# A change to a kernel

A Trainium2 kernel in raw Bass. Each change is traced through the code before it is run; then its result is given, and at the end why.

## The inputs

From the reference program:

~~~python
D_MODEL = 1024
BATCH = 1
SEQ = 512
DEPTH = 1
HEAD_DIM = 64
A_Q_HEADS = 8
A_KV_HEADS = 2
A_GROUP = A_Q_HEADS // A_KV_HEADS
B_GROUPS = ((128, 1), (512, 4), (2048, 16))
B_HEADS_PER_GROUP = 4
B_HEADS = B_HEADS_PER_GROUP * len(B_GROUPS)
GRID_W = 64
ROPE_THETA = 10000.0
Q_BLOCK = 128
N_EXPERTS = 16
EXPERT_FF = 1024
EC_CAPACITY_FACTOR = 2
NORM_EPS = 1e-6
NEG_INF = -1e30
A_Q_W = A_Q_HEADS * HEAD_DIM
A_KV_W = A_KV_HEADS * HEAD_DIM
B_W = B_HEADS * HEAD_DIM
B_OUT_W = B_HEADS_PER_GROUP * HEAD_DIM
N_IN = A_Q_W + 2 * A_KV_W + 3 * B_W + 2 * D_MODEL
kernel_name = "hybrid_gqa2drope_dilated_alibi_ecmoe"
_drawn_inputs = setup_inputs
def setup_inputs(seed: int = 0) -> dict:
    key = jax.random.key(seed)
    ks = jax.random.split(key, 16)
    f32 = jnp.float32
    nrm = lambda k, shape, fan_in: jax.random.normal(k, shape, f32) * (fan_in ** -0.5)
    gain = lambda k, shape: 1.0 + 0.02 * jax.random.normal(k, shape, f32)
    return {
        "x": jax.random.normal(ks[0], (BATCH, SEQ, D_MODEL), f32),
        "norm1_g": gain(ks[1], (DEPTH, D_MODEL)),
        "w_in": nrm(ks[2], (DEPTH, D_MODEL, N_IN), D_MODEL),
        "b_gates": 0.1 * jax.random.normal(ks[3], (DEPTH, 2 * D_MODEL), f32),
        "q_norm_g": gain(ks[4], (DEPTH, HEAD_DIM)),
        "k_norm_g": gain(ks[5], (DEPTH, HEAD_DIM)),
        "w_o_a": nrm(ks[6], (DEPTH, A_Q_W, D_MODEL), A_Q_W),
        "w_o_b": nrm(ks[7], (DEPTH, B_OUT_W, D_MODEL), B_OUT_W),
        "w_out": nrm(ks[8], (DEPTH, D_MODEL, D_MODEL), D_MODEL),
        "norm2_g": gain(ks[9], (DEPTH, D_MODEL)),
        "w_router": nrm(ks[10], (DEPTH, D_MODEL, N_EXPERTS), D_MODEL),
        "w_gate": nrm(ks[11], (DEPTH, N_EXPERTS, D_MODEL, EXPERT_FF), D_MODEL),
        "w_up": nrm(ks[12], (DEPTH, N_EXPERTS, D_MODEL, EXPERT_FF), D_MODEL),
        "w_down": nrm(ks[13], (DEPTH, N_EXPERTS, EXPERT_FF, D_MODEL), EXPERT_FF),
        "normf_g": gain(ks[14], (D_MODEL,)),
    }
def setup_inputs(seed=0):
    import zlib
    import numpy as np
    out = dict(_drawn_inputs(seed))
    spreads = {}
    factors = {'norm1_g': 7.175,
     'b_gates': 7.675,
     'q_norm_g': 8.0,
     'k_norm_g': 8.0,
     'norm2_g': 3.278,
     'normf_g': 2.876}
    for name, (base, spread) in spreads.items():
        noise = np.random.default_rng([zlib.crc32(name.encode()), seed]).standard_normal(out[name].shape)
        drawn = base * np.exp(spread * noise) if base else spread * noise
        out[name] = __import__('jax').numpy.asarray(drawn.astype(out[name].dtype))
    for name, factor in factors.items():
        out[name] = (out[name] * factor).astype(out[name].dtype)
    return out
~~~

## The kernel

This version passes the check below. Parts that the changes do not touch are left out, as marked.

~~~python
import math
from contextlib import ExitStack
import numpy as np
import concourse.bass as bass
from concourse import mybir
ALU = mybir.AluOpType
ACT = mybir.ActivationFunctionType
F32 = mybir.dt.float32
F32R = mybir.dt.float32r
AX = mybir.AxisListType.X
P = 128
SEQ = 512
D = 1024
NT = SEQ // P
KC = D // P
HD = 64
A_HEADS, A_KV = 8, 2
# ... lines 18 to 22 left out
NE = 16
FF = 1024
CAP = 2 * SEQ // NE
# ... lines 26 to 42 left out
SCALE = HD ** -0.5
SLOPES = [2.0 ** (-8.0 * (i + 1) / B_HEADS) for i in range(B_HEADS)]
# ... lines 45 to 52 left out
def encoder_block(nc, x, norm1_g, w_in, b_gates, q_norm_g, k_norm_g, w_o_a, w_o_b, w_out, norm2_g,
                  w_router, w_gate, w_up, w_down, normf_g, identity, rope, distance, slots, out):
    strips = strips_in_order()
    at = {s: n for n, s in enumerate(strips)}
# ... lines 57 to 60 left out
    x_t = x[0].rearrange("(i c) d -> i c d", c=NT)
# ... lines 62 to 64 left out
    def sb(name, shape, kib, dt=F32):
        return nc.alloc_sbuf_tensor_at(name, [P] + shape, dt, offset=base + int(kib * KIB))
# ... lines 67 to 76 left out
    ident = sb("ident", [P], 104)
    small = sb("small", [256], 104.5)
    rope_t = sb("rope_t", [2, 2, NT, HD], 105.5)
    W0 = 111.5
# ... lines 81 to 83 left out
    rope_in = sb("rope_in", [2, NT, HD], W0 + 16)
    t1 = sb("t1", [A_HEADS + A_KV, HD], W0 + 16)
    t2 = sb("t2", [A_HEADS + A_KV, HD], W0 + 18.5)
    pT = sb("pT", [2, NT, SEQ], W0)
    probs_a = [sb(f"probs_a{i}", [SEQ], W0 + 16 + 2 * i) for i in range(3)]
    probs_b = [sb(f"probs_b{i}", [SEQ + 2 * P], W0 + at_) for i, at_ in enumerate((16, 19, 56))]
    vB = sb("vB", [NT, B_W], W0 + 22)
    vA = sb("vA", [NT, A_KV_W], W0 + 34)
    qA = sb("qA", [A_HEADS, SEQ], W0 + 36, F32R)
# ... lines 93 to 100 stand in the diff
    kB = sb("kB", [2, NG, 2, SEQ], W0 + 72, F32R)
    qB_next = sb("qB_next", [2, SEQ], 105.5, F32R)
    stage_e = sb("stage_e", [2, SEQ], W0 + 60)
    m_a = sb("m_a", [SEQ], W0 + 48)
    m_b = sb("m_b", [SEQ], W0 + 50)
    mT_hi = sb("mT_hi", [KC, SEQ], W0 + 64, F32R)
    mT_lo = sb("mT_lo", [KC, SEQ], W0 + 80, F32R)
    x2 = sb("x2", [NT, D], 80)
    out_hi = sb("out_hi", [HALF_OUT, KC, P], W0, F32R)
# ... lines 110 to 112 left out
    LANES = 32 + NE
# ... lines 114 to 125 left out
    other = sb("other", [CAP], 100)
# ... lines 127 to 134 left out
    HALF = KC // 2
# ... lines 136 to 171 left out
    with ExitStack() as ctx:
        def sem(name):
            return ctx.enter_context(nc.semaphore(name))
        psum = ctx.enter_context(nc.psum_tensor("psum", [P, 8, 512], F32))
        bank = [psum[:, i, :] for i in range(8)]
# ... lines 177 to 182 left out
        tp = bank[4:8]
        ident_in = sem("ident_in")
        ones_set = sem("ones_set")
        g1_in = sem("g1_in")
        g1_spread = sem("g1_spread")
# ... lines 188 to 194 stand in the diff
        w_hi_done = sem("w_hi_done")
        neg_half_set = sem("neg_half_set")
        sumsq_done = sem("sumsq_done")
        ms_done = sem("ms_done")
# ... lines 199 to 203 left out
        proj_done = sem("proj_done")
        proj_read_act = sem("proj_read_act")
        proj_read_dve = sem("proj_read_dve")
        dve_step = sem("dve_step")
        first_gates_open = sem("first_gates_open")
# ... lines 209 to 217 stand in the diff
        probs_normed = sem("probs_normed")
        probs_turned = sem("probs_turned")
        pT_done = sem("pT_done")
        pv_done = sem("pv_done")
# ... lines 222 to 302 left out
        NA = A_HEADS * NT
        RES0 = g_at[("res", 0, 0)]
        N_COL = 2 * NG * 2
        N_TOK = 4 * NT
        def raw_home(n):
            kind, i = strips[n][0:2]
# ... lines 309 to 354 left out
        def wait_part_in(eng, m):
            if m % 2 and not parted(m // 2):
                return
            own = [n for n in tenants[place_of(m)] if n <= m and (n % 2 == 0 or parted(n // 2))]
# ... lines 359 to 367 stand in the diff
            if hp and g == 0:
                return qB_next[:, hh, :]
            if hp and g == 1:
                return (oT_hi, oT_lo)[hh][:, OA + 1, :]
            return qB[:, g, hh, :]
# ... lines 373 to 381 left out
        def wait_sum(eng, c, f):
            eng.wait_ge(scattered, 8 * (PAIRS - 1) + LAST_PIECES.index((c, f)) + 1)
# ... lines 384 to 388 left out
        def wait_split(eng, n):
            eng.wait_ge(w_split, n + 1)
# ... lines 391 to 400 left out
        def wait_used(eng, n):
            kind, i = strips[n][0:2]
            if kind in "av":
                eng.wait_ge(proj_done, g_at[("tok", kind, (i >= 2) * 2 if kind == "a" else (i >= 4) * 4, NT - 1)] + 1)
            elif kind in "qk":
                eng.wait_ge(proj_done, g_at[("col",) + strips[n]] + 1)
            elif kind == "wo":
                eng.wait_ge(branch_done, 2 * (i + 1))
            else:
                eng.wait_ge(proj_done, g_at[("gate", i, int(kind == "gb"))] + 1)
        block = ctx.enter_context(nc.Block())
        @block.sync
        def _(sp):
            def load_x(c):
                sp.dma_start(x_in[:, c, :], x_t[:, c, :]).then_inc(x_tile_in[c], 16)
            def load_strip(n):
                s = strips[n]
                home, before = raw_home(n), before_in_home(n)
                if before is not None:
                    wait_split(sp, before)
                raw = first_raw[:, home - RING] if home >= RING else w_raw[:, home]
                done = w_raw_in[home]
                if s[0] == "wo":
                    cols = slice(P * s[1], P * (s[1] + 1))
                    sp.dma_start(raw[:, 0:OA, :], w_oa_k[:, :, cols]).then_inc(done, 16)
                    sp.dma_start(raw[:, OA:OA + OB, :], w_ob_k[:, :, cols]).then_inc(done, 16)
                    return
                if s[0] == "out":
                    sp.dma_start(raw, w_out_k[:, :, P * s[1]:P * (s[1] + 1)]).then_inc(done, 16)
# ... lines 430 to 436 left out
                sp.dma_start(raw, w_in_k[:, :, col:col + P]).then_inc(done, 16)
# ... lines 438 to 441 left out
            def load_part(m):
                n = PART * D
                place = place_of(m)
                wait_place_free(sp, m)
                sp.dma_start(wslot[place][:, :, :].rearrange("p k n -> p (k n)"),
                             rows_of(m // 2)[:, n * (m % 2):n * (m % 2) + n]).then_inc(w_slot_in[place], 16)
            def load_half(half):
# ... lines 449 to 452 left out
                wait_place_free(sp, 2 * half)
                wait_place_free(sp, 2 * half + 1)
                place = place_of(2 * half)
                sp.dma_start(wide_slot[place // 2][:, :], rows_of(half)).then_inc(w_slot_in[place], 16)
            load_x(0)
            for n in range(len(strips)):
# ... lines 459 to 462 left out
                if strips[n] == ("wo", 2):
                    sp.wait_ge(pv_done, OA + OB)
                    load_part(0)
                    load_part(2)
# ... lines 467 to 473 stand in the diff
            load_half(2)
            sp.wait_ge(m_lo_done, KC)
            load_part(6)
            load_part(8)
            wait_split(sp, len(strips) - 1)
            load_part(9)
            load_part(10)
            sp.wait_ge(proj_done, len(groups))
# ... lines 482 to 485 left out
            for n, (c, f) in enumerate(OUT_PIECES):
                cols = slice(SEQ * f, SEQ * f + SEQ)
                if (c, f) in GAINED:
                    sp.wait_ge(fin_act_done, GAINED.index((c, f)) + 1)
                else:
                    sp.wait_ge(fin_done, FINISHED.index((c, f)) + 1)
                sp.dma_start(out_t[:, c, cols], fin[:, c, cols]).then_inc(out_written, 16)
            sp.wait_ge(out_written, 16 * 2 * NT)
        @block.gpsimd
        def _(pool):
# ... lines 496 to 498 left out
            def power(sums, into, n, width, counted, done, first):
                pool.tensor_scalar(into, sums, 1.0 / width, EPS, ALU.mult, ALU.add).then_inc(counted, 1)
                pool.wait_ge(counted, first + 1)
                pool.tensor_tensor(into, into, neg_half[:, 0:n], ALU.pow).then_inc(done, 1)
            def power_of_means(c, i):
                first, second = (ssq_half[:, 2 * c + f:2 * c + f + 1] for f in range(2))
                pool.wait_ge(ssq3, 2 * i + 2)
                pool.tensor_scalar(rstd[:, c:c + 1], second, first, EPS, ALU.add, ALU.add).then_inc(ssq3_summed, 1)
# ... lines 507 to 530 left out
            for n, (c, h) in enumerate(LOW_BY_POOL):
                pool.wait_ge(xn_copied, n + 1)
                cols = slice(SEQ * h, SEQ * h + SEQ)
                pool.tensor_tensor(xn_lo[:, c, cols], xn_raw[n % 2][:, :], xn_hi[:, c, cols].bitcast(F32),
                                   ALU.subtract).then_inc(xn_lo_pool, 1)
# ... lines 536 to 540 left out
        def _(act_):
            act_.dma_start(ident[:, :], identity).then_inc(ident_in, 16)
            act_.dma_start(g1_row[0:1, :], norm1_g).then_inc(g1_in, 16)
            def square_x(c):
                act_.wait_ge(x_tile_in[c], 16)
# ... lines 546 to 549 left out
            def high_hT(c):
                act_.wait_ge(x_turned, c + 1)
                act_.activation(hT_hi[:, :, P * c:P * c + P], turned_two[c % 2], ACT.Copy).then_inc(hT_hi_done, 1)
            def split_hi(n):
# ... lines 554 to 561 left out
                act_.activation(hi, raw, ACT.Copy).then_inc(w_hi_done, 1)
# ... lines 563 to 569 left out
            for dst, src in ((gq, q_norm_g), (gk, k_norm_g)):
                act_.dma_start(dst[:, :], src[0].partition_broadcast(P)).then_inc(rope_parts_in, 16)
# ... lines 572 to 585 left out
            def read_tok(kind, p, c):
                n = g_at[("tok", kind, p, c)]
                src = bank[bank_of[n]][:, 0:P * (2 if (kind, p) in (("a", 0), ("v", 4)) else 4)]
                act_.wait_ge(proj_done, n + 1)
                if kind == "v":
                    width = src.shape[1]
                    act_.activation(vB[:, c, P * p:P * p + width], src, ACT.Copy).then_inc(proj_read_act, 1)
                elif p == 0:
                    act_.activation(zA[:, c, 0:4, :], src.rearrange("p (h d) -> p h d", d=HD),
                                    ACT.Copy).then_inc(proj_read_act, 1)
# ... lines 596 to 613 stand in the diff
                for n in then:
# ... lines 615 to 626 stand in the diff
                act_.activation(probs_of(u)[:, 0:width], src, ACT.Exp, bias=column(nmax, u),
                                scale=1.0 if u < NA else -1.0,
                                accum_out=column(rsum, u)).then_inc(exp_done, 1)
            def read_probs(u):
                head, c = divmod(u, NT)
                cols = slice(P * c, P * c + P)
# ... lines 633 to 641 left out
            def read_o(i):
                act_.wait_ge(pv_done, i + 1)
                act_.activation(oT_hi[:, i, :], tp[2][:, :], ACT.Copy).then_inc(o_hi_done, 1)
            def high_col(g, hh):
                _, kind, grp, hp = col_groups[g]
                act_.wait_ge(proj_done, N_TOK + g + 1)
                src = bank[bank_of[N_TOK + g]]
                half = slice(HD * hh, HD * hh + HD)
                other = slice(HD - HD * hh, 2 * HD - HD * hh)
                if kind == "q":
                    last = act_.activation(q_of(hp, hh, grp)[half, :], src[half, :], ACT.Copy,
                                           scale=SCALE / SLOPES[2 * hp + hh])
                else:
                    act_.activation(kB[half, hh, grp, 0, :], src[half, :], ACT.Copy)
                    last = act_.activation(kB[other, hh, grp, 1, :], src[half, :], ACT.Copy)
                last.then_inc(col_hi_done, 1)
            for u in range(NA + 4):
                if u < NA:
# ... lines 660 to 665 stand in the diff
                    filled = filled_at(A_FILL, g)
                    if u == filled + 2:
                        high_col(g, 0)
                    if u == filled + 3:
                        high_col(g, 1)
                    if u == filled + 4 and g < 2 * KC // RING:
                        split_hi(at[col_groups[g][1:]] + RING)
# ... lines 673 to 676 left out
            for hp in range(2):
                first, end = NA + 2 * NT * hp, NA + 2 * NT * (hp + 1)
# ... lines 679 to 684 left out
                for u in range(first, end + 2):
# ... lines 686 to 700 left out
                    for g in range(2) if hp else ():
                        if u == first + filled_at(B_FILL[1], g) + 2:
                            n = g_at[("gate", 0, g)]
                            act_.wait_ge(proj_done, n + 1)
# ... lines 705 to 713 left out
            for j in range(KC):
# ... lines 715 to 717 left out
                for b in range(2) if j else ():
                    n = g_at[("gate", j, b)]
                    act_.wait_ge(proj_done, n + 1)
# ... lines 721 to 729 left out
                act_.activation(mT_hi[:, j, :], m_a[:, :], ACT.Copy).then_inc(m_hi_done, 1)
            for n in range(len(strips) - RING, len(strips)):
                split_hi(n)
            def square_x2(n, c, p, cols, into):
# ... lines 734 to 736 left out
                act_.activation(squares2[:, cols], x2[:, c, cols], ACT.Square, accum_out=into).then_inc(sumsq2, 1)
# ... lines 738 to 754 left out
            def high_xn(c):
                act_.wait_ge(rstd2, c + 1)
                act_.activation(xn_hi[:, c, :].rearrange("p (h k i) -> p h k i", h=2, k=HALF),
                                x2[:, c, :].rearrange("p (h i k) -> p h k i", h=2, k=HALF), ACT.Copy,
                                scale=rstd[:, c:c + 1]).then_inc(xn_hi_done, 1)
# ... lines 760 to 771 left out
            for n, (c, h) in enumerate(LOW_BY_POOL):
# ... lines 773 to 778 left out
                act_.activation(xn_raw[n % 2][:, :].rearrange("p (k i) -> p k i", k=HALF),
                                x2[:, c, cols].rearrange("p (i k) -> p k i", k=HALF), ACT.Copy,
                                scale=rstd[:, c:c + 1]).then_inc(xn_copied, 1)
# ... lines 782 to 806 left out
            def high_y(p, e):
                wait_part_used(act_, part_at(p, w_down, 1, e, HALF - 1))
                if p and e == 0:
                    act_.wait_ge(added, 8 * p)
                for f in range(2):
                    act_.activation(y_hi[CAP * e:CAP * e + CAP, SEQ * f:SEQ * f + SEQ],
                                    bank[4 + e][CAP * f:CAP * f + CAP, :], ACT.Copy).then_inc(y_hi_done, 1)
# ... lines 814 to 816 left out
            for p in range(PAIRS):
                if p == PAIRS - 1:
                    act_.wait_ge(give_turned, PAIRS)
                    act_.dma_start(gf[0:1, :], normf_g).then_inc(gf_in, 16)
                    act_.activation(ident_r[:, :], ident[:, :], ACT.Copy).then_inc(ident_r_done, 1)
# ... lines 822 to 824 left out
                    for f in range(2):
                        act_.activation(gf[:, SEQ * f:SEQ * f + SEQ], bank[2 + f][:, :], ACT.Copy).then_inc(gf_done, 1)
# ... lines 827 to 839 left out
            for n, (c, f) in enumerate(SQUARED):
                wait_sum(act_, c, f)
                if (c, f) in GAINED:
                    act_.wait_ge(gained, GAINED.index((c, f)) + 1)
# ... lines 844 to 847 left out
            for n, (c, f) in enumerate(GAINED):
                act_.wait_ge(rstd3, SUM_TILES.index(c) + 1)
                cols = slice(SEQ * f, SEQ * f + SEQ)
                act_.activation(fin[:, c, cols], fin[:, c, cols], ACT.Copy, scale=rstd[:, c:c + 1]).then_inc(fin_act_done, 1)
        @block.tensor
        def _(pe):
# ... lines 854 to 868 left out
            def pp_take(n):
                before = [m for m in range(n) if bank_of[m] == bank_of[n]]
                if before:
                    m = before[-1]
                    if by_act[m]:
                        pe.wait_ge(proj_read_act, sum(by_act[:m + 1]))
                    else:
                        pe.wait_ge(proj_read_dve, m + 1 - sum(by_act[:m + 1]))
            def res_steps(p, c, k0, k1, parts_done=None):
                n, (first, width) = g_at[("res", p, c)], res_part(p, c)
                if k0 == 0:
                    wait_split(pe, at[("out", first + width - 1)])
                    pp_take(n)
                parts = (out_hi, out_lo) if p == 0 else (w_hi, w_lo)
                some = slice(first % HALF_OUT, first % HALF_OUT + width)
                cols = slice(P * c, P * c + P)
                for k in range(k0, k1):
                    if parts_done is not None:
                        pe.wait_ge(parts_done, k + 1)
                    mm = split_product(bank[bank_of[n]][:, 0:width * P], k, KC, [t[:, k, cols] for t in (mT_hi, mT_lo)],
# ... lines 889 to 903 stand in the diff
                    wait_split(pe, n0)
                    pp_take(n)
                for k in range(k0, k1):
                    mm = split_product(bank[bank_of[n]], k, KC, [w[:, k, :] for w in parts_of(n0)[1:]],
                                       [t[:, k, :] for t in (hT_hi, hT_lo)])
                if k1 == KC:
                    mm.then_inc(proj_done, 1)
            def col_group(group, n0):
                col_steps(group, n0, 0, KC)
            def fill(plan, i, todo, lead=0):
# ... lines 914 to 930 stand in the diff
                into = bank[bank_of[n]][:, 0:2 * P]
                pe.wait_ge(w_hi_done, s + 2)
                pe.wait_ge(hT_hi_done, c + 1)
                if c >= 2:
# ... lines 935 to 946 left out
                for k in range(KC):
                    mm = pe.matmul(into, hT_lo[:, k, cols], first_hi[:, :, k, :], start=False, stop=(k == KC - 1))
                mm.then_inc(proj_done, 1)
# ... lines 950 to 953 left out
            for f in range(2):
                mm = pe.matmul(bank[2 + f][:, :], ones[0:1, :], g1_row[0:1, SEQ * f:SEQ * f + SEQ],
                               start=True, stop=True)
            mm.then_inc(g1_spread, 1)
# ... lines 958 to 965 left out
            for kind, i in (("a", 2), ("v", 4)):
                for c in range(NT):
                    tok_group(kind, i, c)
            tok_group("v", 0, 0)
            tok_group("v", 0, 1)
# ... lines 971 to 981 stand in the diff
                    mm = pe.matmul(pp[u % 3][:, :], qA[:, h, P * c:P * c + P],
                                   kA[:, h // (A_HEADS // A_KV), v, :], start=(v == 0), stop=(v == 1))
                mm.then_inc(score_done, 1)
            def scores_b(u):
                head, c = divmod(u - NA, NT)
                cols = slice(P * c, P * c + P)
                if u >= NA + 2:
                    pe.wait_ge(nmax_done, u - 1)
                for g in range(NG):
                    dst = scores_two[u % 2][:, 0:SEQ] if g == 0 else \
                        scores_two[u % 2][:, SEQ + P * (g - 1):SEQ + P * g]
                    for v in range(2):
                        keys = kB[:, head % 2, g, v, :] if g == 0 else kB[:, head % 2, g, v, cols]
                        mm = pe.matmul(dst, q_of(head // 2, head % 2, g)[:, cols], keys, start=(v == 0), stop=(v == 1))
                mm.then_inc(score_done, 1)
# ... lines 997 to 1009 left out
            def values_a(i):
# ... lines 1011 to 1013 left out
                kv = 2 * i // (A_HEADS // A_KV)
                for k in range(NT):
                    for hh in range(2):
                        mm = pe.matmul(tp[2][HD * hh:HD * hh + HD, :], vA[:, k, HD * kv:HD * kv + HD],
                                       pT[:, hh, k, :], start=(k == 0), stop=(k == NT - 1))
                mm.then_inc(pv_done, 1)
            def values_b(hp):
# ... lines 1021 to 1027 left out
                for g in range(1, NG):
                    for c in range(NT):
                        for hh in range(2):
                            v0 = HD * (g * B_HPG + 2 * hp + hh)
                            cols = slice(P * c, P * c + P)
                            mm = pe.matmul(tp[2][HD * hh:HD * hh + HD, cols], vB[:, c, v0:v0 + HD],
                                           pT_dil[:, hh, g - 1, cols], start=False, stop=(g == NG - 1),
                                           skip_group_check=True)
# ... lines 1036 to 1042 stand in the diff
                if u + 2 < NA:
                    scores_a(u + 2)
                if u > 1 and u % (2 * NT) == 1:
                    values_a(u // (2 * NT) - 1)
                fill(A_FILL, u, cols_a, A_LEAD)
# ... lines 1048 to 1050 left out
            for hp in range(2):
                todo = [(g, at[g[1:]]) for g in col_groups[N_COL_A:N_COL_A + 1]] if hp == 0 else \
                    [(("gate", 0, 0), at[("ga", 0)]), (("gate", 0, 1), at[("gb", 0)])]
                first, end = NA + 2 * NT * hp, NA + 2 * NT * (hp + 1)
# ... lines 1055 to 1088 left out
            for j in range(KC):
# ... lines 1090 to 1098 left out
                for b, (k0, k1) in enumerate(((0, OA), (OA, OA + OB))):
                    for k in range(k0, k1):
                        mm = split_product(tp[2 * (j % 2) + b][:, :], k - k0, k1 - k0,
                                           [w[:, n0 % RING, k, :] for w in (w_hi, w_lo)],
                                           [t[:, k, :] for t in (oT_hi, oT_lo)])
                    mm.then_inc(branch_done, 1)
# ... lines 1105 to 1113 left out
            def route(c, k0=0, k1=KC):
                pe.wait_ge(h2T_act_done, c + 1)
                pe.wait_ge(h2T_dve_done, c + 1 + (k0 > 0))
                if c >= 2:
                    pe.wait_ge(smax_done, c - 1)
                for k in range(k0, k1):
                    mm = pe.matmul(bank[logit_bank[c]][:, 0:NE], h2T[:, c % 2, k, :], w_rt[:, k, :],
# ... lines 1121 to 1123 left out
            def route_two():
# ... lines 1125 to 1127 left out
                for k in range(KC):
                    j = k % 4
                    mm = pe.matmul(bank[logit_bank[1]][32 * j:32 * j + 32, P:3 * P], w_rt_wide[:, k, :],
# ... lines 1131 to 1137 left out
            def turn_aff(j):
                two = aff_wide[:, 2 * j:2 * j + 2, :].rearrange("p c e -> p (c e)")[:, 0:LANES]
# ... lines 1140 to 1185 left out
            def gather_slots(p, into):
# ... lines 1187 to 1191 left out
                for c in range(NT):
                    mm = pe.matmul(into[:, 0:4], pick[:, c, :, :], aff_parts[:, c, 2 * p:2 * p + 2, :],
                                   start=(c == 0), stop=(c == NT - 1))
                mm.then_inc(slots_gathered, 1)
            def gather_first(c, n):
                cols = slice(2 * P * n, 2 * P * n + 2 * P)
                for part in (xn_hi, xn_lo):
                    mm = pe.matmul(bank[6 + n][:, 0:2 * P], pick[:, c, :, :], part[:, c, cols],
# ... lines 1200 to 1208 left out
            def gather(p, f):
# ... lines 1210 to 1215 left out
                for c in range(NT):
                    for part in (xn_hi, xn_lo):
                        mm = pe.matmul(bank[6 + f][:, :], pick[:, c, :, :], part[:, c, cols],
# ... lines 1219 to 1266 left out
            def down(p, e, between):
# ... lines 1268 to 1276 left out
                for h in range(2):
                    for k in range(HALF):
# ... lines 1279 to 1281 left out
                        for f in range(2):
                            mm = pe.matmul(bank[4 + e][CAP * f:CAP * f + CAP, :],
# ... lines 1284 to 1289 left out
            def scatter(p, tiles):
                pe.wait_ge(give_done, p + 1)
                pe.wait_ge(y_lo_done, 4 * p + 4)
                for c in tiles:
                    for f in range(2):
# ... lines 1295 to 1298 left out
                        for part in (y_hi, y_lo):
                            mm = pe.matmul(bank[added_bank(c, f)][:, :], give[:, p % 2, P * c:P * c + P],
# ... lines 1301 to 1312 left out
            def between_gates(p):
                def first(step):
# ... lines 1315 to 1330 left out
            def spread_gf():
# ... lines 1332 to 1334 left out
                for f in range(2):
                    mm = pe.matmul(bank[2 + f][:, :], ones_row[0:1, :], gf[0:1, SEQ * f:SEQ * f + SEQ],
# ... lines 1337 to 1425 left out
        def _(dve):
            steps = [0]
            def settle(ins):
                ins.then_inc(dve_step, 1)
                steps[0] += 1
                dve.wait_ge(dve_step, steps[0])
            dve.memset(ones[:, :], 1.0).then_inc(ones_set, 1)
            def norm_x(c):
                dve.wait_ge(rstd_done, c + 1)
                dve.wait_ge(g1_spread, 1)
                dve.scalar_tensor_tensor(x_in[:, c, :], x_in[:, c, :], rstd[:, c:c + 1], g1_wide,
                                         ALU.mult, ALU.mult).then_inc(x_normed, 1)
            def low_hT(c):
                dve.wait_ge(hT_hi_done, c + 1)
                cols = slice(P * c, P * c + P)
                dve.tensor_tensor(hT_lo[:, :, cols], turned_two[c % 2], hT_hi[:, :, cols].bitcast(F32),
                                  ALU.subtract).then_inc(hT_lo_done, 1)
            def split_lo(n):
                dve.wait_ge(w_hi_done, n + 1)
                raw, hi, lo = parts_of(n)
                dve.tensor_tensor(lo, raw, hi.bitcast(F32), ALU.subtract).then_inc(w_split, 1)
# ... lines 1447 to 1459 left out
            for n, g in enumerate((gq, gk)):
                dve.tensor_tensor(rope_t[:, n, 0, :, :], rope_in[:, 0, :, :],
                                  g[:, :].unsqueeze(1).to_broadcast([P, NT, HD]), ALU.mult)
                g_b = g[:, :].rearrange("p (a b i) -> p a b i", a=2, b=2)
                for b in range(2):
                    dst = rope_t[:, n, 1, :, :].rearrange("p c (a b i) -> p c a b i", a=2, b=2)[:, :, :, b, :]
                    src = rope_in[:, 1, :, :].rearrange("p c (a b i) -> p c a b i", a=2, b=2)[:, :, :, b, :]
                    last = dve.tensor_tensor(dst, src, g_b[:, :, 1 - b, :].unsqueeze(1)
# ... lines 1468 to 1473 stand in the diff
            for c in range(NT):
                if c in (1, 2):
                    split_lo(6 + 2 * c)
                    split_lo(7 + 2 * c)
                if c:
                    dve.wait_ge(a_sumsq, c)
                settle(dve.tensor_tensor(t1[:, :, :], zA[:, c], zA[:, c], ALU.mult))
                dve.tensor_reduce(ssqA[:, NH * c:NH * c + NH], t1[:, :, :], AX, ALU.add).then_inc(a_sumsq, 1)
            dve.wait_ge(a_sumsq, NT)
            for c in range(NT):
# ... lines 1484 to 1488 left out
                for n, h0, h1 in ((0, 0, A_HEADS), (1, A_HEADS, NH)):
                    nh = h1 - h0
                    dve.tensor_tensor(t1[:, h0:h1, :], zA[:, c, h0:h1, :],
                                      rope_t[:, n, 0, c, :].unsqueeze(1).to_broadcast([P, nh, HD]), ALU.mult)
                    z_b = zA[:, c, h0:h1, :].rearrange("p h (a b i) -> p h a b i", a=2, b=2)
                    t_b = t2[:, h0:h1, :].rearrange("p h (a b i) -> p h a b i", a=2, b=2)
                    s_b = rope_t[:, n, 1, c, :].rearrange("p (a b i) -> p a b i", a=2, b=2)
                    for b in range(2):
                        last = dve.tensor_tensor(t_b[:, :, :, b, :], z_b[:, :, :, 1 - b, :],
# ... lines 1498 to 1515 stand in the diff
                p = probs_of(u)[:, 0:width]
                dve.tensor_scalar(p, p, column(rinv, u), None, ALU.mult).then_inc(probs_normed, 1)
            def low_o(i):
                dve.wait_ge(o_hi_done, i + 1)
                dve.tensor_tensor(oT_lo[:, i, :], tp[2][:, :], oT_hi[:, i, :].bitcast(F32), ALU.subtract)\
                    .then_inc(o_lo_done, 1)
            def low_col(g, hh):
                _, kind, grp, hp = col_groups[g]
                dve.wait_ge(col_hi_done, 2 * g + hh + 1)
                src = bank[bank_of[N_TOK + g]]
                half = slice(HD * hh, HD * hh + HD)
                other = slice(HD - HD * hh, 2 * HD - HD * hh)
                if kind == "q":
                    q = q_of(hp, hh, grp)
                    last = dve.scalar_tensor_tensor(q[other, :], src[half, :], SCALE / SLOPES[2 * hp + hh],
                                                    q[half, :].bitcast(F32), ALU.mult, ALU.subtract)
                else:
                    hi = kB[half, hh, grp, 0, :].bitcast(F32)
                    dve.tensor_tensor(kB[other, hh, grp, 0, :], src[half, :], hi, ALU.subtract)
                    last = dve.tensor_tensor(kB[half, hh, grp, 1, :], src[half, :], hi, ALU.subtract)
# ... lines 1536 to 1541 stand in the diff
                        .then_inc(nmax_done, 1)
                if 1 <= u <= NA:
                    norm_probs(u - 1, SEQ)
                for g in range(N_COL_A):
# ... lines 1546 to 1557 left out
            for hp in range(2):
                first, end = NA + 2 * NT * hp, NA + 2 * NT * (hp + 1)
# ... lines 1560 to 1590 left out
            for j in range(KC):
# ... lines 1592 to 1609 left out
                dve.tensor_tensor(m_a[:, :], m_a[:, :], m_b[:, :], ALU.add).then_inc(merged, 1)
                if j < KC - 1:
                    split_lo(at[("wo", j)] + RING)
                dve.wait_ge(m_hi_done, j + 1)
                dve.tensor_tensor(mT_lo[:, j, :], m_a[:, :], mT_hi[:, j, :].bitcast(F32), ALU.subtract)\
                    .then_inc(m_lo_done, 1)
            for n in range(len(strips) - RING, len(strips)):
                split_lo(n)
            def add_residual(p, c):
# ... lines 1619 to 1625 stand in the diff
            def read_h2(c, n=None, k0=HALF, k1=KC):
                dve.wait_ge(x2_turned, c + 1 if n is None else n)
                if c >= 2 and k0 == HALF:
                    dve.wait_ge(logits_done, c - 1)
                dve.tensor_copy(h2T[:, c % 2, k0:k1, :],
                                tp[2 * (c % 2) + 1][:, P * (k0 - HALF):P * (k1 - HALF)]
                                .rearrange("p (k i) -> p k i", i=P)).then_inc(h2T_dve_done, 1)
            def route_max(c):
# ... lines 1634 to 1636 left out
                dve.tensor_scalar(logit[:, c, :], bank[logit_bank[c]][:, 0:NE], smax[:, c:c + 1], rstd[:, c:c + 1],
                                  ALU.add, ALU.mult).then_inc(smax_done, 1)
# ... lines 1639 to 1643 left out
            def low_xn(c, h):
                dve.wait_ge(xn_hi_done, c + 1)
                cols = slice(SEQ * h, SEQ * h + SEQ)
                dve.scalar_tensor_tensor(xn_lo[:, c, cols].rearrange("p (k i) -> p k i", k=HALF),
                                         x2[:, c, cols].rearrange("p (i k) -> p k i", k=HALF), rstd[:, c:c + 1],
                                         xn_hi[:, c, cols].rearrange("p (k i) -> p k i", k=HALF).bitcast(F32),
                                         ALU.mult, ALU.subtract).then_inc(xn_lo_done, 1)
# ... lines 1651 to 1759 left out
            def low_y(p, e):
                for f in range(2):
                    dve.wait_ge(y_hi_done, 4 * p + 2 * e + f + 1)
                    rows, cols = slice(CAP * e, CAP * e + CAP), slice(SEQ * f, SEQ * f + SEQ)
                    dve.tensor_tensor(y_lo[rows, cols], bank[4 + e][CAP * f:CAP * f + CAP, :],
                                      y_hi[rows, cols].bitcast(F32), ALU.subtract).then_inc(y_lo_done, 1)
            def add(p, tiles=range(NT)):
# ... lines 1767 to 1824 left out
def shape_constants():
    f = np.float32
    token = NT * np.arange(P)[:, None] + np.arange(NT)[None, :]
    half = HD // 2
# ... lines 1829 to 1863 left out
~~~

## The check

Each version is built for the chip and then run in the instruction-level simulator with its race detector on. The run must end, and the outputs must be finite and agree with the reference within bounds. A version can fail by a data race, a semaphore race, a deadlock, NaN or inf, wrong values, a read of memory that it has not written, or a refusal by the build. The simulator fills memory that was never written with NaN and refuses most reads of bytes that still belong to an earlier tile. The race detector takes semaphore waits and drains, with what follows from them, as order. Queue order serves between TensorE's matmuls and transposes, except in the row-tile case below; on another engine it does not order a compute instruction's write after an earlier compute instruction's read, whatever the distance. It also counts as data races, when nothing orders them, two engines on one PSUM bank and 32-partition quadrant, reads included; two matmuls from different row tiles of one tiling mode into one bank and quadrant; and two Pool instructions in which different Q7 cores both read or both write the same 16 partitions, the cores being counted from each operand's start partition. A wait on an engine's compute instruction covers its earlier compute instructions. Most reads of SBUF or PSUM bytes last written under another tensor's name are refused, padding included.

## Change 1, to the kernel above

~~~diff
--- before.py
+++ after.py
@@ -93,8 +93,7 @@
     kA = sb("kA", [A_KV, 2, SEQ], W0 + 52, F32R)
     dist = sb("dist", [NT, SEQ + 2 * P], W0 + 36)
     pT_dil = sb("pT_dil", [2, 2, SEQ], W0 + 48)
-    q_parts = sb("q_parts", [2, A_HEADS, 2, HD], W0, F32R)
-    k_parts = sb("k_parts", [2, A_KV, 3, HD], W0 + 8, F32R)
+    rotated = sb("rotated", [2, A_HEADS + A_KV, HD], W0)
     squares = sb("squares", [D], W0 + 60)
     zA = sb("zA", [NT, A_HEADS + A_KV, HD], W0 + 60)
     qB = sb("qB", [NG, 2, SEQ], W0 + 60, F32R)
@@ -188,7 +187,6 @@
         rope_parts_in = sem("rope_parts_in")
         gains_in = sem("gains_in")
         x_tile_in = [sem(f"x_tile_in{c}") for c in range(NT)]
-        x_again_in = [sem(f"x_again_in{c}") for c in range(NT)]
         dist_in = sem("dist_in")
         w_raw_in = [sem(f"w_raw_in{i}") for i in range(RING + 2)]
         w_split = sem("w_split")
@@ -209,9 +207,10 @@
         a_sumsq = sem("a_sumsq")
         a_ms = sem("a_ms")
         a_rstd = sem("a_rstd")
-        a_parts = sem("a_parts")
+        a_rotated = sem("a_rotated")
         a_turned = sem("a_turned")
-        a_turned_read = sem("a_turned_read")
+        a_hi_done = sem("a_hi_done")
+        a_lo_done = sem("a_lo_done")
         score_done = sem("score_done")
         nmax_done = sem("nmax_done")
         exp_done = sem("exp_done")
@@ -359,9 +358,17 @@
             eng.wait_ge(w_slot_in[place_of(m)], 16 * len(own))
         col_groups = [g for g in groups if g[0] == "col"]
         N_COL_A = 2 * NG + 1
-        A_LEAD = 3
+        A_LEAD = 4
         A_FILL = [min(N_COL_A * KC, A_LEAD + 2 + (i + 1) * (N_COL_A * KC - A_LEAD - 2) // (NA - 2)) for i in range(NA)]
         B_FILL = ([2, 3, 4, 5, 6, 8, 8, 8], [3, 6, 8, 8, 11, 14, 16, 16])
+        Q_BANKS, K_BANK = (0, 1, 3, 0), 2
+        A_READ = [("q", 0), ("q", 1), ("q", 2), ("k", 0), ("q", 3), ("k", 1)]
+        def a_read(kind, i):
+            return 2 * (A_READ.index((kind, i)) + 1)
+        def halves_of(hh):
+            return slice(HD * hh, HD * hh + HD), slice(HD - HD * hh, 2 * HD - HD * hh)
+        def turned_q(c, hh):
+            return tp[Q_BANKS[c]][halves_of(hh)[0], :].rearrange("p (h i) -> p h i", i=P)
         def filled_at(plan, g):
             return next(i for i, steps in enumerate(plan) if steps >= KC * (g + 1))
         def q_of(hp, hh, g):
@@ -467,7 +474,7 @@
                 if strips[n] == ("out", D // P - 1):
                     sp.wait_ge(branch_done, 2 * KC)
                     for c in range(NT):
-                        sp.dma_start(x2[:, c, :], x_t[:, c, :]).then_inc(x_again_in[c], 16)
+                        sp.dma_start(x2[:, c, :], x_t[:, c, :]).then_inc(x_tile_in[c], 16)
                     sp.wait_ge(proj_done, g_at[("gate", KC - 1, 1)] + 1)
                     load_part(1)
                     load_part(3)
@@ -596,18 +603,16 @@
                 else:
                     act_.activation(zA[:, c, 4:10, :], src[:, 0:3 * P].rearrange("p (h d) -> p h d", d=HD), ACT.Copy)
                     act_.activation(vA[:, c, :], src[:, 3 * P:4 * P], ACT.Copy).then_inc(proj_read_act, 1)
-            def read_turned(c):
-                for b in range(3):
-                    n = 3 * c + b
-                    act_.wait_ge(a_turned, n + 1)
-                    src = tp[n % 4][:, :].rearrange("p (h i) -> p h i", i=P)
-                    cols = slice(P * c, P * c + P)
-                    if b < 2:
-                        act_.activation(qA[:, 4 * b:4 * b + 4, cols], src, ACT.Copy, scale=SCALE)\
-                            .then_inc(a_turned_read, 1)
-                    else:
-                        dst = kA[:, :, :, cols].rearrange("p k v i -> p (k v) i")
-                        act_.activation(dst, src, ACT.Copy).then_inc(a_turned_read, 1)
+            def high_q(c):
+                act_.wait_ge(a_turned, c + 1)
+                for hh in range(2):
+                    act_.activation(qA[halves_of(hh)[0], hh:A_HEADS:2, P * c:P * c + P], turned_q(c, hh), ACT.Copy,
+                                    scale=SCALE).then_inc(a_hi_done, 1)
+            def high_k(kv):
+                act_.wait_ge(a_turned, NT)
+                half, other = halves_of(kv)
+                for v, rows in enumerate((half, other)):
+                    act_.activation(kA[rows, kv, v, :], tp[K_BANK][half, :], ACT.Copy).then_inc(a_hi_done, 1)
             for kind, p, then in (("a", 0, (6, 7)), ("a", 2, (8, 9, 10, 11)), ("v", 4, (12, 13))):
                 for c in range(NT):
                     read_tok(kind, p, c)
@@ -615,12 +620,13 @@
                     split_hi(n)
             read_tok("v", 0, 0)
             read_tok("v", 0, 1)
-            read_turned(0)
+            high_q(0)
             read_tok("v", 0, 2)
-            read_turned(1)
+            high_q(1)
+            high_q(2)
             read_tok("v", 0, 3)
-            read_turned(2)
-            read_turned(3)
+            high_k(0)
+            high_q(3)
             def soft_exp(u, width, src):
                 act_.wait_ge(nmax_done, u + 1)
                 wait_probs_free(act_, u)
@@ -660,6 +666,8 @@
                     soft_exp(u, SEQ, pp[u % 3][:, :])
                     if u == 3 * NA // 4:
                         act_.dma_start(dist[:, :, :], distance).then_inc(dist_in, 16)
+                if u == 3:
+                    high_k(1)
                 if 2 <= u < NA + 2:
                     read_probs(u - 2)
                 for g in range(N_COL_A):
@@ -889,15 +897,17 @@
                                        [w[:, some, k, :] for w in parts])
                 if k1 == KC:
                     mm.then_inc(proj_done, 1)
-            def tok_group(kind, i, c):
+            def tok_group(kind, i, c, k0=0, k1=KC):
                 n, cols, parts = g_at[("tok", kind, i, c)], slice(P * c, P * c + P), tok_parts(kind, i)
                 width = parts[0].shape[1]
-                wait_split(pe, at[(kind, i + width - 1)])
-                pp_take(n)
-                for k in range(KC):
+                if k0 == 0:
+                    wait_split(pe, at[(kind, i + width - 1)])
+                    pp_take(n)
+                for k in range(k0, k1):
                     mm = split_product(bank[bank_of[n]][:, 0:P * width], k, KC, [t[:, k, cols] for t in (hT_hi, hT_lo)],
                                        [w[:, :, k, :] for w in parts])
-                mm.then_inc(proj_done, 1)
+                if k1 == KC:
+                    mm.then_inc(proj_done, 1)
             def col_steps(group, n0, k0, k1):
                 n = g_at[group]
                 if k0 == 0:
@@ -914,17 +924,14 @@
                 for step in range(plan[i - 1] if i else lead, plan[i]):
                     col_steps(*todo[step // KC], step % KC, step % KC + 1)
             def turn_a(c):
-                pe.wait_ge(a_parts, c + 1)
-                for b in range(3):
-                    n = 3 * c + b
-                    if n >= 4:
-                        pe.wait_ge(a_turned_read, n - 3)
-                    for i in range(4):
-                        src = q_parts[:, c % 2, 4 * b + i, :, :] if b < 2 else \
-                            k_parts[:, c % 2, i // 2, i % 2:i % 2 + 2, :]
-                        t = pe.transpose(tp[n % 4][:, P * i:P * i + P],
-                                         src.rearrange("p a d -> p (a d)").bitcast(F32), ident[:, :])
-                    t.then_inc(a_turned, 1)
+                pe.wait_ge(a_rotated, c + 1)
+                if c == NT - 1:
+                    pe.wait_ge(a_lo_done, a_read("q", 0))
+                two = [rotated[:, c % 2, 2 * i:2 * i + 2, :].rearrange("p h d -> p (h d)") for i in range(5)]
+                pe.transpose(tp[K_BANK][:, P * c:P * c + P], two[4], ident[:, :])
+                for i in range(4):
+                    t = pe.transpose(tp[Q_BANKS[c]][:, P * i:P * i + P], two[i], ident[:, :])
+                t.then_inc(a_turned, 1)
             def first_group(c):
                 s = at[("a", 0)]
                 n, cols = g_at[("tok", "a", 0, c)], slice(P * c, P * c + P)
@@ -971,11 +978,16 @@
             turn_a(0)
             tok_group("v", 0, 2)
             turn_a(1)
-            tok_group("v", 0, 3)
+            tok_group("v", 0, 3, 0, HALF)
             turn_a(2)
+            tok_group("v", 0, 3, HALF, KC)
             turn_a(3)
             def scores_a(u):
                 h, c = divmod(u, NT)
+                for kind, i, first in (("k", 0, 0), ("q", 3, 2), ("k", 1, 2 * NT)):
+                    if u == first:
+                        pe.wait_ge(a_hi_done, a_read(kind, i))
+                        pe.wait_ge(a_lo_done, a_read(kind, i))
                 if u >= 3:
                     pe.wait_ge(exp_done, u - 2)
                 for v in range(2):
@@ -1036,7 +1048,6 @@
                 mm.then_inc(pv_done, 1)
             cols_a = [(g, at[g[1:]]) for g in col_groups[:N_COL_A]]
             col_steps(*cols_a[0], 0, A_LEAD)
-            pe.wait_ge(a_turned_read, 3 * NT)
             scores_a(0)
             scores_a(1)
             for u in range(NA):
@@ -1468,6 +1479,20 @@
                                              .to_broadcast([P, NT, 2, HD // 4]), ALU.mult)
             settle(last)
             NH = A_HEADS + A_KV
+            def low_q(c):
+                for hh in range(2):
+                    dve.wait_ge(a_hi_done, a_read("q", c) - 1 + hh)
+                    half, other = halves_of(hh)
+                    q, cols = qA[:, hh:A_HEADS:2, :], slice(P * c, P * c + P)
+                    dve.scalar_tensor_tensor(q[other, :, cols], turned_q(c, hh), SCALE, q[half, :, cols].bitcast(F32),
+                                             ALU.mult, ALU.subtract).then_inc(a_lo_done, 1)
+            def low_k(kv):
+                dve.wait_ge(a_hi_done, a_read("k", kv) - 1)
+                half, other = halves_of(kv)
+                src, high = tp[K_BANK][half, :], kA[half, kv, 0, :].bitcast(F32)
+                dve.tensor_tensor(kA[half, kv, 1, :], src, high, ALU.subtract).then_inc(a_lo_done, 1)
+                dve.wait_ge(a_hi_done, a_read("k", kv))
+                dve.tensor_tensor(kA[other, kv, 0, :], src, high, ALU.subtract).then_inc(a_lo_done, 1)
             split_lo(6)
             split_lo(7)
             dve.wait_ge(proj_read_act, 2 * NT)
@@ -1498,18 +1523,15 @@
                                                  s_b[:, :, b, :].unsqueeze(1).to_broadcast([P, nh, 2, HD // 4]),
                                                  ALU.mult)
                 settle(last)
-                settle(dve.tensor_tensor(t1[:, :, :], t1[:, :, :], t2[:, :, :], ALU.add))
                 if c >= 2:
-                    dve.wait_ge(a_turned, 3 * (c - 1))
-                q_hi, q_lo = q_parts[:, c % 2, :, 0, :], q_parts[:, c % 2, :, 1, :]
-                k_p = k_parts[:, c % 2]
-                dve.tensor_copy(q_hi, t1[:, 0:A_HEADS, :])
-                dve.tensor_copy(k_p[:, :, 2, :], t1[:, A_HEADS:NH, :])
-                settle(dve.tensor_copy(k_p[:, :, 0, :], t1[:, A_HEADS:NH, :]))
-                dve.tensor_tensor(q_lo, t1[:, 0:A_HEADS, :], q_hi.bitcast(F32), ALU.subtract)
-                dve.tensor_tensor(k_p[:, :, 1, :], t1[:, A_HEADS:NH, :], k_p[:, :, 0, :].bitcast(F32),
-                                  ALU.subtract).then_inc(a_parts, 1)
-                dve.wait_ge(a_parts, c + 1)
+                    dve.wait_ge(a_turned, c - 1)
+                dve.tensor_tensor(rotated[:, c % 2, :, :], t1[:, :, :], t2[:, :, :], ALU.add).then_inc(a_rotated, 1)
+                dve.wait_ge(a_rotated, c + 1)
+                if c >= 2:
+                    low_q(c - 2)
+            low_q(2)
+            low_k(0)
+            low_q(3)
             def norm_probs(u, width):
                 dve.wait_ge(exp_done, u + 1)
                 settle(dve.reciprocal(column(rinv, u), column(rsum, u)))
@@ -1536,6 +1558,8 @@
                 if hh:
                     last.then_inc(proj_read_dve, 1)
             for u in range(NA + 5):
+                if u == 4:
+                    low_k(1)
                 if u < NA:
                     dve.wait_ge(score_done, u + 1)
                     dve.tensor_reduce(column(nmax, u), pp[u % 3][:, :], AX, ALU.max, negate=True)\
@@ -1619,7 +1643,7 @@
                 n = g_at[("res", p, c)]
                 dve.wait_ge(proj_done, n + 1)
                 if p == 0:
-                    dve.wait_ge(x_again_in[c], 16)
+                    dve.wait_ge(x_tile_in[c], 2 * 16)
                 first, width = res_part(p, c)
                 part = x2[:, c, P * first:P * (first + width)]
                 dve.tensor_tensor(part, part, bank[bank_of[n]][:, 0:P * width], ALU.add).then_inc(proj_read_dve, 1)
~~~

### Trace

1. Hunks in order.
   - `q_parts`/`k_parts` become `rotated` at W0, 2·10·64·4 = 5120 bytes per partition.
   - `x_again_in` goes. `a_parts` and `a_turned_read` are replaced by `a_rotated`, `a_hi_done` and `a_lo_done`.
   - `A_LEAD` goes from 3 to 4. `Q_BANKS`, `K_BANK`, `A_READ`, `a_read`, `halves_of` and `turned_q` are new.
   - The x reload increments `x_tile_in[c]`.
   - ACT: `read_turned` becomes `high_q`/`high_k` on tp banks, qA and kA. The calls are reordered, with `high_k(1)` at u == 3.
   - PE: `tok_group` takes k0/k1. `turn_a` now makes five transposes. `tok_group("v", 0, 3)` is split around `turn_a(2)`. `scores_a` gets waits and the old `3 * NT` wait goes.
   - DVE: `low_q`/`low_k` are new, the rotation sum goes into `rotated`, and `low_k(1)` runs at u == 4.
   - `add_residual` waits for `2 * 16`.

2. `rotated`: slot c%2 is written by the DVE sum. For c = 0 and 1 it is fresh; for c = 2 the line `dve.wait_ge(a_turned, c - 1)` gives 1, and for c = 3 it gives 2. `a_turned` is incremented by the last transpose of `turn_a(c)`, so slot 0 is reused only after `turn_a(0)` has read it. The inputs t1 and t2 are settled before the sum. The next trip overwrites t1 only after `dve.wait_ge(a_rotated, c + 1)`. Its 5120 bytes lie within the 8 KiB that `q_parts` held at W0. pT takes W0 later, filled from probabilities whose scores depend on all four turns. This closes.

3. Transpose layout: `two[i]` is [128, 128], heads 2i and 2i+1. After transposing, rows 0:64 are head 2i and rows 64:128 are head 2i+1. `turned_q(c, hh)` has index i for head 2i+hh, and `qA[..., hh:A_HEADS:2, ...]` names the same heads: for hh = 1 they are 1, 3, 5, 7. `two[4]` puts kv 0 in rows 0:64 and kv 1 in rows 64:128, in columns P·c of tp[2]. Four transposes into one bank preserve its data, because starting a write clears bits only, as the Trainium skill's PSUM page states, and nothing accumulates there.

4. Arithmetic: is the product right when q's half and k's half differ? Take h = 1, kv = 0. q_hi is in 64:128 and q_lo in 0:64. kA v=0 has k_hi in 0:64 and k_lo in 64:128, giving q_lo·k_hi + q_hi·k_lo. kA v=1 has k_lo in 0:64 and k_hi in 64:128, giving q_lo·k_lo + q_hi·k_hi. All four terms appear once. For h = 0 the same four come in the other order. Values are right.

5. Counts: `a_read` gives q0 = 2, q1 = 4, q2 = 6, k0 = 8, q3 = 10, k1 = 12. ACT issues high_q(0), (1), (2), high_k(0), high_q(3), high_k(1), two increments each, in agreement. DVE issues low_q(0) at c = 2, low_q(1) at c = 3, then low_q(2), low_k(0), low_q(3), low_k(1), also in agreement.

6. Could this deadlock? `turn_a(3)` waits for `a_lo_done` ≥ 2, from low_q(0), which runs after the third rotated tile and needs `a_hi_done` 1 and 2, from high_q(0), which needs `a_turned` ≥ 1. None of these needs turn_a(3). ACT's high_q(2) needs `a_turned` 3, from `turn_a(2)`, which PE issues before the second half of v03. `read_tok("v", 0, 3)` follows it on ACT. high_k(0) then needs `a_turned` 4. `scores_a(8)` is issued at PE u = 6 and waits for k1 at 12: ACT supplies it at u = 3 and DVE at u = 4. No cycle is found.

7. Bank reuse by PE: `turn_a(3)` rewrites tp[0]. Low_q(0) has read both halves when `a_lo_done` is 2, and low_q(0) itself waited for both ACT reads. Banks tp[1] and tp[3] are each used once by these turns. The first turn waits on a DVE increment that follows `low_hT`, which waited for the ACT reads of `turned_two`. Later writes of tp[2] by `values_a(0)`, at u = 9, come after `scores_a(8)`, which waits for both k1 counters. This closes on the printed lines. The bank assignment of pp and of projections is in left-out lines.

8. ACT against DVE on the q banks. `high_q(c)` reads rows 0:64 (quadrants 0 and 1) for hh = 0, then rows 64:128 (quadrants 2 and 3) for hh = 1. Low_q with hh = 0 waits for `a_read - 1`, the hh = 0 read, and reads rows 0:64. It may overlap ACT's hh = 1 read, but in other quadrants. With hh = 1 it waits for the full count. The Trainium skill's PSUM page says different quadrants of one bank run clean. The q side closes.

9. Does the same early wait hold for k? In `high_k(kv)`, `for v, rows in enumerate((half, other))` changes only the destination rows; both instructions read `tp[K_BANK][half, :]`. For kv = 0 both read bank 6, rows 0:64, quadrants 0 and 1. The first brings `a_hi_done` to 7, the second to 8.
   DVE's `low_k(0)` starts with `dve.wait_ge(a_hi_done, a_read("k", kv) - 1)`, that is 7, then `dve.tensor_tensor(kA[half, kv, 1, :], src, high, ALU.subtract)` with `src = tp[K_BANK][half, :]`: bank 6, quadrants 0 and 1.
   Is ACT's second read ordered with this DVE read? DVE waits for 8 only after it, at `dve.wait_ge(a_hi_done, a_read("k", kv))`. Its preceding low_q(2) waited for at most 6. On ACT, no wait stands between the two activations. A wait covers earlier instructions of an engine, not the next one. Nothing orders the pair.

10. The Trainium skill's PSUM page says a ScalarE read together with a VectorE read on one bank and quadrant raises the collision error, and the check counts reads too. When DVE has reached its wait by count 7, its subtract begins as ACT runs its second 512-column copy. On a late schedule the overlap may vanish, but no ordering edge appears. kv = 1 repeats the pattern at counts 11 and 12 on quadrants 2 and 3. There DVE may reach the wait with either count already met, again with no edge.
    By contrast `high_col` increments once, on `last`, after both k copies, so `low_col` is held until both PSUM reads are done.

11. Remaining places. The SBUF destinations of the four k instructions are distinct: kA[half, 0], kA[other, 1], kA[half, 1], kA[other, 0]. The subtract reads kA[half, 0] after count 7, which covers its writer. The operands use one PSUM input and one SBUF input each, legal for VectorE. `x_tile_in[c]` reaches 16 and then 32; the reload follows `branch_done` at 2·KC, which comes long after the first-load consumers, so the wait for 32 needs both loads. `tok_group` split at HALF keeps one start and one `proj_done`; turn_a(2) between the halves writes tp[3] and tp[2]. `A_LEAD` = 4 reaches both `col_steps(..., 0, A_LEAD)` and `fill`.

12. Weighing: no value or deadlock fault is found. The unordered ACT and DVE reads of bank 6, quadrants 0 and 1, in high_k(0)/low_k(0) are met first, before any output, and the k1 pair has the same gap. The forecast is a PSUM bank conflict reported as a data race.

Verdict before the run: it fails with a data race (chance of passing: 4 in 100).

### Result

The version failed with a data race.

~~~text
PsumBankConflict: PSUM bank conflict (core 0): DVE READ(psum) and the earlier Activation READ(psum) both use PSUM bank 6, partitions 0-31, and nothing orders them: the earlier instruction is Activation instruction #60 and engine DVE is only synchronized with Activation instructions through #59.
Prior Instruction I-790 : ACT Activation out=[dt.float32r@kA_78_set+131584:[[2048, 64], [1, 512]]] in=[dt.float32@psum_set+3072:[[4096, 64], [1, 512]], 0, 1, 0] func=ActivationFunctionType.Copy  update:S[a_hi_done]++1
Current Instruction I-5842 : DVE TensorTensor wait:S[a_hi_done]>=7 out=[dt.float32r@kA_78_set+512:[[2048, 64], [1, 512]]] in=[dt.float32@psum_set+3072:[[4096, 64], [1, 512]], dt.float32@kA_78_set:[[2048, 64], [1, 512]]] op=AluOpType.subtract  update:S[a_lo_done]++1
~~~

## Trying a fix

Step 9 found this fault. Activation #60 is the second copy in `high_k(0)`, count 8; the DVE subtract in `low_k(0)` waits for 7, covering #59. Both read PSUM bank 6, partitions 0-31. The first wait must count both copies, for each `kv`.

~~~diff
--- before.py
+++ after.py
@@ -1488,9 +1488,8 @@
                                              ALU.mult, ALU.subtract).then_inc(a_lo_done, 1)
             def low_k(kv):
-                dve.wait_ge(a_hi_done, a_read("k", kv) - 1)
+                dve.wait_ge(a_hi_done, a_read("k", kv))
                 half, other = halves_of(kv)
                 src, high = tp[K_BANK][half, :], kA[half, kv, 0, :].bitcast(F32)
                 dve.tensor_tensor(kA[half, kv, 1, :], src, high, ALU.subtract).then_inc(a_lo_done, 1)
-                dve.wait_ge(a_hi_done, a_read("k", kv))
                 dve.tensor_tensor(kA[other, kv, 0, :], src, high, ALU.subtract).then_inc(a_lo_done, 1)
             split_lo(6)
~~~

Waiting for 8, then for 12, puts both DVE subtracts after both Activation reads of bank 6. No count changes, and `high_k` waits for nothing that `low_k` supplies, so no cycle arises: the full counts were already awaited one instruction later. The q side keeps its early wait, where the halves lie in different quadrants. What remains is a hidden second fault in left-out lines, such as a bank that `probs` turns or projections use; that risk looks small. Chance of passing: 89 in 100.

The patched version passed the check.

The run confirms that the full count at the first wait orders both copies before the subtract, for kv 0 and kv 1 alike; the patched version was not run on a chip. This cures the fault. It gives up the overlap of the first k subtract with the second Activation copy, which was the conflict itself, and keeps the rest of the change. The printed lines show no other place to mend.

## Why change 1 failed

The deciding rule is stated by the check and by the Trainium skill's PSUM page: two engines on one bank and 32-partition quadrant conflict, reads included. A chip can be harmed: the page measured wrong data mostly returned when such reads overlap. This kernel on a chip is not run.

Before the change `read_turned`, on ACT alone, read the turned q and k in PSUM, and DVE made its parts in SBUF.

The trace in hindsight. The forecast was right, and steps 8 and 9 decided it: the two ACT reads of a q bank use different quadrants, those of the k bank the same ones. Step 7 says "This closes on the printed lines", but it rested partly on left-out lines: the wait of the first turn on `a_rotated` is printed, but the calls of `low_hT`, the banks of `turned_two`, and which banks the turned probabilities take are not. The kv 1 pair of step 10 has the same gap by the code; the message stops at kv 0, and the patched version removes both.

To carry over. When a wait for an early count lets DVE start between two ScalarE instructions, compare the PSUM source rows of both, not only their destinations. As far as PSUM goes, a wait one short is safe if the remaining instruction touches no bank and quadrant that the DVE instruction uses, or if something else orders the two.
